# A change to a kernel

A Trainium2 kernel in Tile. Each change is traced through the code before it is run; then its result is given, and at the end why.

## The inputs

From the reference program:

~~~python
D_MODEL = 2048
BATCH = 1
SEQ = 256
DEPTH = 1
DEC_BATCH = 8
DEC_SEQ = 4
PAST_LEN = 2048
PAGE_SIZE = 128
N_MEM = 256
EPS = 1e-6
D_INNER = D_MODEL
SSD_HEAD_DIM = 64
SSD_HEADS = D_INNER // SSD_HEAD_DIM
D_STATE = 128
N_GROUPS = 4
HEADS_PER_GROUP = SSD_HEADS // N_GROUPS
SSD_CONV = 4
CONV_DIM = D_INNER + 2 * N_GROUPS * D_STATE
SSD_CHUNK = 128
GLA_HEADS = 4
GLA_KEY_DIM = D_MODEL // 2
GLA_VAL_DIM = D_MODEL
GLA_HEAD_K = GLA_KEY_DIM // GLA_HEADS
GLA_HEAD_V = GLA_VAL_DIM // GLA_HEADS
GATE_RANK = 16
GATE_TAU = 16.0
GLA_CHUNK = 64
CROSS_HEADS = 4
CROSS_HEAD_DIM = D_MODEL // CROSS_HEADS
FFN_DIM = 5632
FFN_CONV = 3
IN_SIZES = (D_INNER, CONV_DIM, SSD_HEADS, GLA_KEY_DIM, GLA_KEY_DIM, GLA_VAL_DIM, GLA_VAL_DIM, GATE_RANK, D_MODEL, D_MODEL)
IN_DIM = D_INNER + CONV_DIM + SSD_HEADS + 2 * GLA_KEY_DIM + 2 * GLA_VAL_DIM + GATE_RANK + 2 * D_MODEL
kernel_name = "hybrid_ssd_gla_memx_convffn_step"
~~~

The reference program's inputs, by name, type and shape:

~~~text
x_prompt: float32 [1, 256, 2048]
x_sample: float32 [8, 4, 2048]
cache_mem_k: float32 [8, 256, 4, 512]
cache_mem_v: float32 [8, 256, 4, 512]
state_ssd_conv: float32 [8, 3, 3072]
state_ssd: float32 [8, 32, 64, 128]
state_gla: float32 [8, 4, 256, 512]
state_ffn_conv: float32 [8, 2, 11264]
mem_prompt: float32 [1, 256, 2048]
norm_mix: float32 [2048]
w_in: float32 [2048, 15408]
ssd_conv_w: float32 [4, 3072]
ssd_conv_b: float32 [3072]
ssd_dt_bias: float32 [32]
ssd_A_log: float32 [32]
ssd_D: float32 [32]
ssd_norm: float32 [2048]
w_ssd_out: float32 [2048, 2048]
w_gla_gate: float32 [16, 1024]
b_gla_gate: float32 [1024]
gla_norm: float32 [512]
w_gla_out: float32 [2048, 2048]
w_mix_out: float32 [2048, 2048]
norm_cross: float32 [2048]
norm_mem: float32 [2048]
w_cq: float32 [2048, 2048]
w_ck: float32 [2048, 2048]
w_cv: float32 [2048, 2048]
w_co: float32 [2048, 2048]
norm_ffn: float32 [2048]
w_up: float32 [2048, 11264]
ffn_conv_w: float32 [3, 11264]
ffn_conv_b: float32 [11264]
w_down: float32 [5632, 2048]
norm_final: float32 [2048]
~~~

## The kernel

This version passes the check below. Parts that the changes do not touch are left out, as marked.

~~~python
from contextlib import ExitStack
import concourse.bass as bass
import concourse.tile as tile
from concourse import mybir
from concourse._compat import with_exitstack
from concourse.masks import make_identity
F32 = mybir.dt.float32
F32R = mybir.dt.float32r
I32 = mybir.dt.int32
ACT = mybir.ActivationFunctionType
ALU = mybir.AluOpType
AX = mybir.AxisListType
PSUM = bass.MemoryType.PSUM
P = 128
D = 2048
KT = D // P
SEQ = 256
NB = 8
NL = 4
NS = NB * NL
T = SEQ + NS
# ... lines 22 to 28 left out
RB = 3
# ... lines 30 to 34 left out
def hybrid_step(ctx: ExitStack, tc: tile.TileContext, I: dict, O: list):
    nc = tc.nc
    (y_p, y_s, o_pconv, o_pssd, o_pgla, o_pffn, o_pmk, o_pmv, o_sconv, o_sssd, o_sgla, o_sffn) = O
    V, S, G = nc.vector, nc.scalar, nc.gpsimd
    MM, TR = nc.tensor.matmul, nc.tensor.transpose
    def pool(name, bufs=1, **kw):
        return tc.tile_pool(name=name, bufs=bufs, reuse_waits="tile", **kw)
    const = ctx.enter_context(pool("const"))
    wp = ctx.enter_context(pool("wp"))
    big = ctx.enter_context(pool("big"))
    dram = ctx.enter_context(tc.tile_pool(name="dram", bufs=1, space=bass.MemoryType.DRAM))
    ps = ctx.enter_context(tc.tile_pool(name="ps", bufs=1, space=PSUM))
    def acc_tile():
        return ps.tile([P, 512], F32, tag="acc", bufs=4, name="acc")
    def mm_tile():
        return ps.tile([P, 512], F32, tag="mm", bufs=3, name="mm")
# ... lines 51 to 53 left out
    make_identity(nc, ident)
    ones = const.tile([P, P], F32, name="ones")
    V.memset(ones, 1.0)
# ... lines 57 to 63 stand in the diff
        V.tensor_tensor(fold4, fold4, ident[:, q * NS:(q + 1) * NS], ALU.add)
    vcol = const.tile([P, 116], F32, name="vcol")
    scw = const.tile([P, 96], F32, name="scw")
# ... lines 67 to 69 left out
    dcol = const.tile([P, KT], F32, name="dcol")
    dtb = const.tile([32, 1], F32, name="dtb")
    alog = const.tile([32, 1], F32, name="alog")
# ... lines 73 to 87 stand in the diff
        while late:
            late.pop(0)()
    def proj_w(load, ncol, X, nk, cons, N=T):
        nt = (ncol + P - 1) // P
        accs = [acc_tile() for _ in range(nt)]
        for k0 in range(0, nk, 4):
            kn = min(4, nk - k0)
            raw = load(k0, kn)
            for s0 in range(0, kn, 2):
                hi, lo = wsplit(raw[:, s0:s0 + 2, :])
                for j in range(nt):
                    m = min(P, ncol - j * P)
                    a = accs[j][0:m, 0:N]
                    cs = slice(j * P, j * P + m)
# ... lines 102 to 113 left out
    def proj(w, c0, ncol, X, nk, cons, row0=0):
        def load(k0, kn):
            return wload(w[row0 + k0 * P:row0 + (k0 + kn) * P, c0:c0 + ncol].rearrange("(k p) n -> p k n", p=P))
        return proj_w(load, ncol, X, nk, cons)
    def run(*gens):
        for g in gens:
            for _ in g:
                pass
# ... lines 122 to 124 left out
    def weave(main, bg, n_main, n_bg):
        done = 0
        for i, _ in enumerate(main):
            while done < (i + 1) * n_bg // n_main:
                if next(bg, STOP) is STOP:
                    break
                done += 1
        run(bg)
    def split_from(hi, lo, src, scale):
        S.activation(hi, src, ACT.Identity, scale=scale)
        V.scalar_tensor_tensor(lo, src, scale, hi, ALU.mult, ALU.subtract)
    def split(hi, lo, src):
        S.copy(hi, src)
        V.tensor_tensor(lo, src, hi, ALU.subtract)
    def diag(blk, src):
        f = blk.rearrange("p b t -> p (b t)")
        V.tensor_copy(bass.AP(f.tensor, f.offset, [list(f.ap[0]), [NS + NL, NB], [1, NL]]),
                      src.rearrange("p (b l) -> p b l", l=NL))
# ... lines 143 to 146 left out
    def halves(alloc, name):
        ts = [alloc(f"{name}{i}") for i in range(2)]
        def at(k, n=None):
            t, o = ts[k // 8], k % 8
            if n is None:
                return t[:, o, :], t[:, 8 + o, :]
            return t[:, o:o + n, :], t[:, 8 + o:8 + o + n, :]
# ... lines 154 to 159 stand in the diff
        S.activation(r, r, ACT.Exp, scale=-0.5)
        return r
    p1_cm = pool("p1")
    p1 = p1_cm.__enter__()
    causal = p1.tile([P, P], F32, name="causal")
    G.affine_select(causal, ones, pattern=[[1, P]], compare_op=ALU.is_ge, fill=0.0, base=0, channel_multiplier=-1)
# ... lines 166 to 168 left out
    bsel = p1.tile([NS, NB, NL], F32, name="bsel")
    G.affine_select(bsel, ones[0:NS, 0:NS], pattern=[[-4, NB], [0, NL]], compare_op=ALU.is_ge, fill=0.0, base=0,
                    channel_multiplier=1)
    G.affine_select(bsel, bsel, pattern=[[4, NB], [0, NL]], compare_op=ALU.is_ge, fill=0.0, base=3, channel_multiplier=-1)
# ... lines 173 to 201 left out
    mg_d = dram.tile([P, KT, T], F32, name="mg_d")
    x_d = dram.tile([P, KT, T], F32, name="x_d")
    h_d = dram.tile([P, KT, T], F32, name="h_d")
    X = halves(bigr, "xn")
    with pool("p0") as p0:
# ... lines 207 to 212 left out
        G.affine_select(smask, causal[0:NS, 0:NS], pattern=[[-4, NB], [0, NL]], compare_op=ALU.is_ge, fill=0.0, base=0,
# ... lines 214 to 216 left out
        gm_f = p0.tile([P, P], F32, name="gm_f")
        G.affine_select(gm_f, causal, pattern=[[-64, 2], [0, 64]], compare_op=ALU.is_ge, fill=0.0, base=0,
                        channel_multiplier=1)
# ... lines 220 to 230 stand in the diff
            for i in range(2):
                TR(a[:, i * P:(i + 1) * P], mt[:, i, k * P:(k + 1) * P], ident)
            split_from(mn_hi[:, k, :], mn_lo[:, k, :], a[:, 0:SEQ], gmem[:, k:k + 1])
        mss = p0.tile([P, 2, 4], F32, name="mss")
# ... lines 235 to 248 stand in the diff
                        yield wsplit(raw[:, k:k + 1, :])
            accs = [acc_tile() for _ in range(2)]
            ws = feed()
            ready = [next(ws) for _ in range(3)] if prep is not None else []
            for kk in range(KT):
                w_ = next(ws, None)
                if w_ is not None:
                    ready.append(w_)
                hi, lo = ready.pop(0)
                for m in range(2):
                    ms_ = slice(m * P, (m + 1) * P)
                    MM(accs[m], mn_hi[:, kk, ms_], hi[:, 0, :], start=(kk == 0), stop=False)
                    MM(accs[m], mn_lo[:, kk, ms_], hi[:, 0, :], start=False, stop=False)
                for m in range(2):
# ... lines 263 to 268 stand in the diff
            G.dma_start(out=dst[0, :, hd, :].rearrange("(m p) d -> p m d", p=P), in_=t)
        def prep_mem(kk):
            if kk == 0:
                a = mm_tile()
                TR(a[:, 0:KT], mrow, ident[0:KT, 0:KT])
                V.tensor_copy(gmem, a[:, 0:KT])
            mem_prep(kk)
            if kk % 2:
# ... lines 277 to 290 stand in the diff
        xs = p0.tile([P, D], F32, name="xs")
        G.memset(xs, 0.0)
        xts = [xp[:, 0, :], xp[:, 1, :], xs]
        G.dma_start(out=dtb, in_=I["ssd_dt_bias"].unsqueeze(1))
        G.dma_start(out=alog, in_=I["ssd_A_log"].unsqueeze(1))
        r = 0
        for nm, n in names:
            G.dma_start(out=vrow[r:r + n, :], in_=I[nm].rearrange("(t p) -> t p", p=P))
# ... lines 299 to 301 left out
        G.dma_start(out=crow, in_=I["ssd_conv_w"].rearrange("k (t p) -> (k t) p", p=P))
        drow = p0.tile([P, 2 * KT], F32, name="drow")
        G.dma_start(out=drow, in_=I["ssd_D"].unsqueeze(0).to_broadcast([P, 2 * KT]))
        srow = p0.tile([96, 6, P], F32, name="srow")
        for q in range(6):
            G.dma_start(out=srow[:, q, :], in_=I["state_ssd_conv"].rearrange("b k c -> (b k) c")[
                :, q * 512:(q + 1) * 512].rearrange("r (t p) -> t r p", p=P))
        G.dma_start(out=xs[0:NS], in_=I["x_sample"].rearrange("b l d -> (b l) d"))
        for i in range(2):
            G.dma_start(out=xp[:, i, :], in_=I["x_prompt"][0, i * P:(i + 1) * P, :])
        def x_norm():
            sp4 = p0.tile([P, 3, 4], F32, name="sp4")
            ss = p0.tile([P, 3], F32, name="ss")
            for i in (2, 0, 1):
                for q in range(4):
                    junk = p0.tile([P, 512], F32, name="junk")
# ... lines 318 to 325 stand in the diff
            TR(a[:, 128:224], crow, ident[0:96, 0:96])
            yield
            V.tensor_copy(vcol[:, 0:r], a[:, 0:r])
# ... lines 329 to 381 left out
        def dt_load(k0, kn):
            raw = wp.tile([P, kn, 112], F32, tag="raw", bufs=RB, name="raw")
# ... lines 384 to 459 left out
    pa = pa_cm.__enter__()
    def a4(name):
        return pa.tile([P, 4, T], F32, tag="a4", bufs=4, name=name)
    def b2(name):
        return pa.tile([P, 512], F32, tag="b2", bufs=10, name=name)
    def r2(name):
        return pa.tile([P, 512], F32R, tag="r2", bufs=3, name=name)
    def c4(shape, name):
        return pa.tile(shape, F32, tag="c4", bufs=6, name=name)
    def e2(name):
        return pa.tile([P, 2, T], F32, tag="e2", bufs=7, name=name)
    def th_tile():
        return pa.tile([P, T], F32, tag="th", bufs=2, name="th")
    def conv_cache(cache, *ch0):
        a = mm_tile()
        TR(a[0:108, 0:P], cache.rearrange("p w c t -> p (w c t)"), ident)
# ... lines 476 to 485 stand in the diff
        S.activation(out, a, ACT.Identity, scale=scw[:, 72 + ct:73 + ct], bias=vcol[:, cb_o + ct:cb_o + ct + 1])
        S.copy(sp[:, :, 3:7], a[:, SEQ:T].rearrange("p (b l) -> p b l", l=NL))
        S.copy(cache[:, 0:3], a[:, SEQ - 3:SEQ])
        S.copy(cache[:, 3:27].rearrange("p (b k) -> p b k", k=3),
               a[:, SEQ:T].rearrange("p (b l) -> p b l", l=NL)[:, :, 1:NL])
        G.tensor_copy(sp[:, :, 0:3], scst[:, ct, :].rearrange("p (b k) -> p b k", k=3))
        outs = out[:, SEQ:T].rearrange("p (b l) -> p b l", l=NL)
        for k in range(3):
            s = 3 - k
            w = scw[:, 24 * k + ct:24 * k + ct + 1]
            V.scalar_tensor_tensor(out[:, s:SEQ], a[:, 0:SEQ - s], w, out[:, s:SEQ], ALU.mult, ALU.add)
# ... lines 497 to 504 left out
        S.activation(th, a, ACT.Tanh, scale=0.5)
# ... lines 506 to 511 left out
    def stack_r(dst, src):
        S.copy(dst, src)
        for q in (1, 3):
            rows = slice(q * NS, (q + 1) * NS)
# ... lines 516 to 523 left out
        for j2 in range(2):
# ... lines 525 to 528 left out
        late.append(lambda cache=cache: conv_cache(cache, 512 * g))
# ... lines 530 to 540 left out
        for j2 in range(2):
# ... lines 542 to 549 left out
    def ssd_scan(g, xsT, sz):
        bT, cT = bc[0, g], bc[1, g]
        h0 = 8 * g
        abs_, sins = [], []
        def load_decay(q):
            ab = e2("ab")
            G.dma_start(out=ab, in_=acum_d[h0 + 2 * q:h0 + 2 * q + 2, :].partition_broadcast(P))
            abs_.append(ab)
        load_decay(0)
        load_decay(1)
        mab = pa.tile([P, 2, NS], F32, tag="mab", bufs=1, name="mab")
# ... lines 561 to 572 stand in the diff
            MM(a[:, t0:t0 + n], bT[:, t0:t0 + n] if i < 2 else bsr[:, 0, :], cT[:, t0:t0 + n], start=True, stop=True)
        cm = b2("cm").rearrange("p (c n) -> p c n", n=P)
        cbm, btok = cm[:, 0:2, :], cm[:, 2:4, :]
        cbs = pa.tile([P, NS], F32, tag="cbs", bufs=1, name="cbs")
# ... lines 577 to 589 left out
        for i in range(2):
# ... lines 591 to 599 left out
            wx.append(weighted(wtok[:, i, h0:h0 + 8], "wx"))
            if i == 0:
                wx0l = weighted(wtok[:, 3, h0:h0 + 8], "wx0l")
# ... lines 603 to 605 left out
        st0 = b2("st0")
        S.copy(st0, a)
        yield
        a = mm_tile()
        for t in range(4):
            MM(a[:, t * P:(t + 1) * P], wx0l[:, t * P:(t + 1) * P], btok[:, 0, :], start=True, stop=False)
# ... lines 612 to 619 stand in the diff
        for u in range(3):
            if u < 2:
                m = c4([P, 4, SEQ], "m")
                ea = b2("ea").rearrange("p (r n) -> p r n", n=P)
                for w in range(2):
                    ab, rr = abs_[2 * u + w], slice(2 * w, 2 * w + 2)
                    for r in range(2):
                        h = h0 + 4 * u + 2 * w + r
                        for c in range(2):
                            S.activation(m[:, 2 * w + r, c * P:(c + 1) * P], ab[:, r, c * P:(c + 1) * P], ACT.Relu,
                                         scale=-1.0, bias=tokc[:, c, 32 + h:33 + h])
                    S.activation(ea[:, rr], ab[:, :, P:SEQ], ACT.Exp)
# ... lines 632 to 639 left out
            if prev is not None:
                uu, pm, pea = prev
                a = mm_tile()
                for w in range(2):
                    o = w * SEQ
                    for s in range(3):
                        for e in range(2):
                            q = 2 * w + e
                            hs = slice((4 * uu + q) * 64, (4 * uu + q + 1) * 64)
                            rows = slice(64 * e, 64 * e + 64)
                            if s == 0:
                                MM(a[rows, o:o + P], xdt[0][:, hs], pm[:, q, 0:P], start=True, stop=True)
                            elif s == 1:
                                MM(a[rows, o + P:o + SEQ], xdt[1][:, hs], pm[:, q, P:SEQ], start=True, stop=False)
                            else:
                                MM(a[rows, o + P:o + SEQ], st0[:, hs], pea[:, q, :], start=False, stop=True)
                for w in range(2):
                    tt = 2 * uu + w
                    tmp = th_tile()
                    V.scalar_tensor_tensor(tmp[:, 0:SEQ], xsT[:, tt, 0:SEQ], dcol[:, 4 * g + tt:4 * g + tt + 1],
                                           a[:, w * SEQ:(w + 1) * SEQ], ALU.mult, ALU.add)
                    V.tensor_tensor(sz[:, tt, 0:SEQ], tmp[:, 0:SEQ], sz[:, tt, 0:SEQ], ALU.mult)
# ... lines 662 to 669 stand in the diff
            S.activation(mss[:, r, :], mab[:, r, :], ACT.Relu, scale=-1.0, bias=acs[:, 2 * g + r:2 * g + r + 1])
        S.activation(mss, mss, ACT.Exp, scale=-1.0)
        V.tensor_tensor(mss, mss, cbs.unsqueeze(1).to_broadcast([P, 2, NS]), ALU.mult)
# ... lines 673 to 676 left out
        xds = b2("xds")
        V.tensor_tensor(heads(xds), heads(a), hb(dtbd[:, h0:h0 + 8], P), ALU.mult)
        wxs = b2("wxs")
        V.tensor_tensor(heads(wxs), heads(a), hb(wtok[:, 2, h0:h0 + 8], P), ALU.mult)
# ... lines 681 to 695 left out
        for q in range(NB // 2):
            sin = sins[q]
# ... lines 698 to 701 left out
            for e in range(2):
# ... lines 703 to 705 left out
                st = b2("st")
# ... lines 707 to 709 left out
            for t2 in range(2):
# ... lines 711 to 718 left out
                for t in (2 * t2, 2 * t2 + 1):
                    for e in range(2):
                        o = (t - 2 * t2) * 256 + e * P
                        b = 2 * q + e
                        sl_ = sin[:, e, t * P:(t + 1) * P]
# ... lines 724 to 733 stand in the diff
            q, c = slice(NS * r, NS * r + NS), slice(256 * r, 256 * r + 256)
            V.tensor_tensor(ys[q, c], ys[q, c], ysa[0][q, c], ALU.add)
        us = b2("us").rearrange("p (t l) -> p t l", l=P)[:, :, 0:NS]
# ... lines 737 to 741 left out
        V.tensor_tensor(us, us, a[:, 0:4 * NS].rearrange("p (t l) -> p t l", l=NS), ALU.add)
        V.tensor_tensor(sz[:, :, SEQ:T], us, sz[:, :, SEQ:T], ALU.mult)
        yield
        acc = pa.tile([P, T], F32, tag="sq", bufs=1, name="sqa")
        for t in range(4):
            if t == 0:
                S.activation(acc, sz[:, t, :], ACT.Square)
            else:
                s = th_tile()
                S.activation(s, sz[:, t, :], ACT.Square)
                V.tensor_tensor(acc, acc, s, ALU.add)
        yield
# ... lines 754 to 761 stand in the diff
        if n % 2 == 0:
            pairs.append(big.tile([P, KT, T], F32R, tag="bigf", bufs=1, name="un"))
        un = pairs[-1][:, 8 * (n % 2):8 * (n % 2) + 8, :]
# ... lines 765 to 769 left out
        fin.append(un)
    def mo_tile(name):
        return pa.tile([P, 2, T], F32, tag="mo", bufs=4, name=name)
    def out_proj(n, take, j2s=range(KT // 2)):
        w = I["w_ssd_out"] if n < 2 else I["w_gla_out"]
        for j2 in j2s:
            yield from proj(w, 256 * j2, 256, paired(pairs[n]), 8, take(j2), row0=1024 * (n % 2))
    def to_dram(dst, j2, fn):
        m = []
        def cons(j, a):
            if j == 0:
                m.append(mo_tile("mo"))
            fn(m[0][:, j, :], a)
# ... lines 783 to 785 left out
    def gate(o, dst, j2s):
        for j2 in j2s:
            yield from proj(I["w_in"], o + 256 * j2, 256, X, KT,
                            to_dram(dst, j2, lambda m, a: S.activation(m, a, ACT.Tanh, scale=0.5)))
    def first_half(n, dst):
        return out_proj(n, lambda j2: to_dram(dst, j2, lambda m, a: S.copy(m, a)))
    def gated_a():
        got = []
# ... lines 794 to 810 stand in the diff
        yield from out_proj(1, take)
    def gla_proj(h, out):
        vT, sr = a4("vT"), a4("sr")
        for j2 in range(2):
            def consv(j, a, j2=j2):
                S.copy(vT[:, 2 * j2 + j, :], a)
            yield from proj(I["w_in"], O_V + 512 * h + 256 * j2, 256, X, KT, consv)
        for j2 in range(2):
            def consr(j, a, j2=j2):
                silu2(a, sr[:, j2 * 2 + j, :])
            yield from proj(I["w_in"], O_R + 512 * h + 256 * j2, 256, X, KT, consr)
        eb, qe, ke, kd = e2("eb"), e2("qe"), e2("ke"), e2("kd")
        kde = pa.tile([P, 2, 2, 64], F32, tag="kde", bufs=1, name="kde")
        gw = b2("gw")[:, 0:256]
        for q in (1, 2, 3):
            G.dma_start(out=gw[32 * q:32 * q + 16], in_=I["w_gla_gate"][:, 256 * h:256 * h + 256])
# ... lines 827 to 868 left out
        for _ in proj(I["w_in"], O_K + 256 * h, 256, X, KT, consk):
# ... lines 870 to 873 left out
    def gla_scan(h, eb, qe, ke, kd, kde, vT, sr):
        sq = pa.tile([P, T], F32, tag="sq", bufs=1, name="sqa")
        sins = []
        def load_state(b):
            sin = c4([P, 2, 512], "sin")
            G.dma_start(out=sin, in_=I["state_gla"][b, h].rearrange("(k p) v -> p k v", p=P))
            sins.append(sin)
# ... lines 881 to 900 left out
        for i, (t0, n) in enumerate(TOK):
# ... lines 902 to 927 left out
        vst = r2("vst")
# ... lines 929 to 964 left out
        for b in range(4):
            load_state(b)
        yield
        osa = la_tile()
        MM(osa, atsl, vst, start=True, stop=False)
        for q in range(2):
            for k in (1, 0):
                for j in (3, 2, 1, 0):
                    b = 4 * q + j
                    MM(osa[NS * j:NS * j + NS, :], qdm[:, k, b, :], sins[b][:, k, :], start=False, stop=(q == 1 and k == 0))
            yield
            for b in range(4 * q, 4 * q + 4):
# ... lines 977 to 986 stand in the diff
                if b + 4 < NB:
                    load_state(b + 4)
        os_ = b2("os")
        S.copy(os_, osa)
# ... lines 991 to 996 left out
        yield from finish(sr, sq, rg, False)
# ... lines 998 to 1005 left out
        for _ in range(n):
# ... lines 1007 to 1009 left out
    run(start(0))
    ga = gate(O_GA, ga_d, range(KT // 2))
    gb = gate(O_GB, gb_d, range(KT // 2 - 1))
    for n in range(8):
# ... lines 1014 to 1019 left out
        elif n < 4:
            parts = [nxt, steps(ga, 16 if n == 0 else 24)]
# ... lines 1022 to 1027 stand in the diff
    def bigr2(name):
        return pb.tile([P, KT, T], F32R, tag="bigr2", bufs=2, name=name)
    mx = halves(bigr2, "mx")
# ... lines 1031 to 1033 left out
    def load_b(j2):
        ts = [pc.tile([P, 2, T], F32, tag="mbg", bufs=9, name=x) for x in ("mb", "mg", "gb")]
        for t, d in zip(ts, (mb_d, mg_d, gb_d)):
            if j2 < 7 or d is not gb_d:
                G.dma_start(out=t, in_=d[:, 2 * j2:2 * j2 + 2, :])
        gated.append(ts)
    order = [7] + list(range(7))
    for j2 in order[:3]:
# ... lines 1042 to 1059 left out
        G.dma_start(out=m, in_=x_d[:, 2 * j2:2 * j2 + 2, :])
        hx.append(m)
    for j2 in range(3):
        load_x(j2)
    run(out_proj(3, gated_b, order))
    def sq_add(acc, ht, t):
        if t == 0:
            S.activation(acc, ht, ACT.Square)
        else:
            sq = pb.tile([P, T], F32, tag="sq", bufs=2, name="sq")
            S.activation(sq, ht, ACT.Square)
            V.tensor_tensor(acc, acc, sq, ALU.add)
    def added(ht, t, a, gcol, out, acc):
        V.tensor_tensor(ht, a, ht, ALU.add)
# ... lines 1074 to 1081 stand in the diff
    acc = pb.tile([P, T], F32, tag="sqa", bufs=1, name="sqa")
    for j2 in range(KT // 2):
        def cons(j, a, j2=j2):
            added(hx[j2][:, j, :], 2 * j2 + j, a, vec("norm_cross"), hn, acc)
        run(proj(I["w_mix_out"], 256 * j2, 256, mx, KT, cons))
        G.dma_start(out=h_d[:, 2 * j2:2 * j2 + 2, :], in_=hx[j2])
        if j2 + 3 < KT // 2:
            load_x(j2 + 3)
    rst.append(acc)
# ... lines 1091 to 1096 left out
    def k4(name):
        return px.tile([P, 4, 256], F32, tag="k4", bufs=4, name=name)
# ... lines 1099 to 1105 left out
    qsm = px.tile([P, 4, NS], F32, name="qsm")
# ... lines 1107 to 1128 left out
        S.activation(out, src, ACT.Exp, scale=SC, bias=mx[0:n], accum_out=sm[0:n])
# ... lines 1130 to 1146 left out
    rc = []
    def q_proj(hd):
        qp = []
# ... lines 1150 to 1172 stand in the diff
        vq = big.tile([P, 4, 2, 512], F32, tag="bigf", bufs=1, name="vq")
        def rows():
            while loads and len(got) < 4:
                got.append(mem_rows(*loads.pop(0)))
            return got.pop(0)
        a = mm_tile()
        for e in range(4):
            for i in (3, 2, 1, 0):
                MM(a[32 * i:32 * i + 32, e * P:(e + 1) * P], ident[:, 32 * e:32 * e + 32], qsm.rearrange("p d t -> p (d t)"),
                   start=True, stop=True)
        for i in range(4):
            r = slice(32 * i, 32 * i + 32)
            for q in range(2):
# ... lines 1186 to 1206 stand in the diff
        for d2 in range(2):
            a = transpose_half(kp, d2)
            split(kh[:, 2 * d2:2 * d2 + 2, :], kl[:, 2 * d2:2 * d2 + 2, :], a)
            yield
        for q in range(2):
            for half in range(2):
                scores(q, half)
# ... lines 1214 to 1220 stand in the diff
        prs = []
        for l in range(2):
            a = mm_tile()
            ls = slice(l * P, (l + 1) * P)
            for d in range(4):
                qh, ql = (x[:, d % 2, ls] for x in qps[hd][d // 2])
# ... lines 1227 to 1282 left out
        for d in range(4):
# ... lines 1284 to 1289 left out
            split(*(x[:, 0:SEQ] for x in co(4 * hd + d)), a[:, 0:SEQ])
            yield
        os_ = k4("os").rearrange("p d m -> p (d m)")[:, 0:512]
        S.copy(os_, osa)
# ... lines 1294 to 1297 left out
        split(*(x[:, :, SEQ:T] for x in co(4 * hd, 4)),
              a[:, 0:4 * NS].rearrange("p (d l) -> p d l", l=NS))
        yield
    res = {}
# ... lines 1302 to 1308 stand in the diff
    px_cm.__exit__(None, None, None)
    pf = ctx.enter_context(pool("pf"))
# ... lines 1311 to 1315 left out
    for j2 in range(KT // 2):
        G.dma_start(out=h[:, 2 * j2:2 * j2 + 2, :], in_=h_d[:, 2 * j2:2 * j2 + 2, :])
    acc = pb.tile([P, T], F32, tag="sqa", bufs=1, name="sqa")
# ... lines 1319 to 1321 left out
    for i in range(5):
        src = I["ffn_conv_w"][i] if i < 3 else I["ffn_conv_b"] if i == 3 else I["norm_final"]
        G.dma_start(out=frow[0:88 if i < 4 else KT, i, :], in_=src.rearrange("(t p) -> t p", p=P))
    crows = I["state_ffn_conv"].rearrange("b k c -> (b k) c").rearrange("r (i q t p) -> i t r q p", i=2, t=4, p=P)
    for i in range(2):
        for t in range(4):
            r0 = 64 * i + 16 * t
# ... lines 1329 to 1343 left out
    run(*wo[:5])
    late.append(ffn_cols)
# ... lines 1346 to 1355 stand in the diff
        V.tensor_tensor(u, a[:, 0:SEQ], rf[0][:, 0:SEQ], ALU.mult)
        V.tensor_tensor(sp[:, :, 2:6], a[:, SEQ:T].rearrange("p (b l) -> p b l", l=NL),
                        rf[0][:, SEQ:T].rearrange("p (b l) -> p b l", l=NL), ALU.mult)
        w2, wb = fcol[:, 2, ct:ct + 1], fcol[:, 3, ct:ct + 1]
        S.activation(out[:, 0:SEQ], u, ACT.Identity, scale=w2, bias=wb)
        S.copy(cache[:, 0:2], u[:, SEQ - 2:SEQ])
        S.copy(cache[:, 2:18].rearrange("p (b k) -> p b k", k=2), sp[:, :, 4:6])
        outs = out[:, SEQ:T].rearrange("p (b l) -> p b l", l=NL)
        V.tensor_scalar(outs, sp[:, :, 2:6], w2, wb, ALU.mult, ALU.add)
        for k in range(2):
            s = 2 - k
            V.scalar_tensor_tensor(outs, sp[:, :, k:k + 4], fcol[:, k, ct:ct + 1], outs, ALU.mult, ALU.add)
            V.scalar_tensor_tensor(out[:, s:SEQ], u[:, 0:SEQ - s], fcol[:, k, ct:ct + 1], out[:, s:SEQ], ALU.mult, ALU.add)
    def ffn_caches(todo):
        a = mm_tile()
        for i, (ch0, cache) in enumerate(todo):
            TR(a[0:72, i * P:(i + 1) * P], cache.rearrange("p c t -> p (c t)"), ident)
        n = len(todo)
        st = pf.tile([72, 4, P], F32, tag="fcs", bufs=2, name="fcs")
        S.copy(st[:, 0:n].rearrange("r n p -> r (n p)"), a[0:72, 0:n * P])
        for i, (ch0, cache) in enumerate(todo):
# ... lines 1377 to 1380 left out
    def ffn_up(b0, n):
        pr = bigr2("pr")
        todo = []
        for q0 in range(b0, b0 + n, 4):
            st = fst[:, q0 // 4]
            ca = pf.tile([P, 18, 4], F32, tag="fca", bufs=3, name="fca")
            cg = pf.tile([P, 18, 4], F32, tag="fcg", bufs=3, name="fcg")
            for j2 in range(2):
# ... lines 1389 to 1392 left out
                def consg(j, a, j2=j2, av=av, st=st):
# ... lines 1394 to 1398 left out
                    kk = q0 - b0 + t
                    split(pr[:, kk, :], pr[:, BLK + kk, :], gv)
                c0 = (q0 + 2 * j2) * P
# ... lines 1402 to 1407 left out
    facc = pf.tile([P, T], F32, name="facc")
# ... lines 1409 to 1413 left out
        for j2 in range(KT // 2):
# ... lines 1415 to 1424 left out
    sql = pf.tile([P, T], F32, name="sql")
# ... lines 1426 to 1433 left out
    rows = [(0, slice(0, P)), (P, slice(0, P)), (T - P, slice(P - NS, P))]
    def tail_rows(t):
        for i, (t0, r) in enumerate(rows):
            if t % 4 == 0:
                ybank[i] = mm_tile()
            TR(ybank[i][:, (t % 4) * P:(t % 4 + 1) * P], h[:, t, t0:t0 + P], ident)
            if t % 4 == 3 and t < KT - 1:
                q = t // 4
                (S.copy if i != 1 else V.tensor_copy)(yrow[i][r, q * 512:(q + 1) * 512], ybank[i][r, :])
    pend = None
    for i, (b0, n) in enumerate(blocks):
        pr = ffn_up(b0, n)
        if pend is not None:
            ffn_down(*pend, False)
        pend = (b0, n, pr)
    ffn_down(*pend, True)
# ... lines 1450 to 1460 stand in the diff
        src = yrow[i][r, c0:c1] if c1 <= 1536 else ybank[i][r, 0:512]
        if eng is S:
            S.activation(yrow[i][r, c0:c1], src, ACT.Identity, scale=fr[r, i:i + 1])
        else:
            V.tensor_scalar(yrow[i][r, c0:c1], src, fr[r, i:i + 1], None, ALU.mult)
    def store(i, c0, c1):
        t0, r = rows[i]
        dst = y_p[0, t0:t0 + P, :] if i < 2 else y_s.rearrange("b l d -> (b l) d")
# ... lines 1469 to 1476 stand in the diff
    scaled(V, 2, 0, 1536)
    scaled(S, 2, 1536, 2048)
    store(2, 0, 2048)
_INS = ['x_prompt', 'x_sample', 'cache_mem_k', 'cache_mem_v', 'state_ssd_conv', 'state_ssd', 'state_gla',
        'state_ffn_conv', 'mem_prompt', 'norm_mix', 'w_in', 'ssd_conv_w', 'ssd_conv_b', 'ssd_dt_bias', 'ssd_A_log',
# ... lines 1482 to 1486 left out
def kernel(**inputs):
# ... lines 1488 to 1493 left out
    arrays, ins = {}, {}
    for name in _INS:
        a = _np.ascontiguousarray(inputs[name])
        arrays[f"in_{name}_dram"] = a
        ins[name] = nc.dram_tensor(f"in_{name}_dram", a.shape, _mybir.dt.from_np(a.dtype), kind="ExternalInput").ap()
# ... lines 1499 to 1504 left out
~~~

## The check

Each version is built for the chip and then run in the instruction-level simulator with its race detector on. The run must end, and the outputs must be finite and agree with the reference within bounds. A version can fail by a data race, a semaphore race, a deadlock, NaN or inf, wrong values, a read of memory that it has not written, or a refusal by the build. The simulator fills memory that was never written with NaN and refuses most reads of bytes that still belong to an earlier tile. Tile gives a tile its slot at its first write; tiles of one tag take their slots in the order in which the code first writes them, while other ready work may be reordered; a deadlock over slots is found when the kernel is built. The race detector takes semaphore waits and drains, with what follows from them, as order. Queue order serves between TensorE's matmuls and transposes, except in the row-tile case below; on another engine it does not order a compute instruction's write after an earlier compute instruction's read, whatever the distance. It also counts as data races, when nothing orders them, two engines on one PSUM bank and 32-partition quadrant, reads included; two matmuls from different row tiles of one tiling mode into one bank and quadrant; and two Pool instructions in which different Q7 cores both read or both write the same 16 partitions, the cores being counted from each operand's start partition. A wait on an engine's compute instruction covers its earlier compute instructions. Most reads of SBUF or PSUM bytes last written under another tensor's name are refused, padding included.

## Change 1, to the kernel above

~~~diff
--- before.py
+++ after.py
@@ -57,7 +57,7 @@
     epsc = const.tile([P, 3], F32, name="epsc")
     V.memset(epsc[:, 0:1], EPS)
     V.memset(epsc[:, 1:2], 4.0 * EPS)
-    S.copy(epsc[:, 2:3], epsc[:, 0:1])
+    S.activation(epsc[:, 2:3], epsc[:, 0:1], ACT.Sqrt)
     fold4 = const.tile([P, NS], F32, name="fold4")
     V.tensor_tensor(fold4, ident[:, 0:NS], ident[:, NS:2 * NS], ALU.add)
     for q in (2, 3):
@@ -73,15 +73,33 @@
     def vec(name):
         o, n = vofs[name]
         return vcol[:, o:o + n]
+    last_lo = [None]
     def wsplit(raw):
         hi = wp.tile(list(raw.shape), F32R, tag="whi", bufs=WB, name="whi")
         S.copy(hi, raw)
         lo = wp.tile(list(raw.shape), F32R, tag="wlo", bufs=WB, name="wlo")
-        V.tensor_tensor(lo, raw, hi, ALU.subtract)
+        last_lo[0] = V.tensor_tensor(lo, raw, hi, ALU.subtract)
         return hi, lo
+    asked, ready_out = [], []
+    def behind(raw_dma):
+        for w in ready_out:
+            w[0] -= 1
+        if asked or (ready_out and ready_out[0][0] <= 0):
+            with tc.issue_after(raw_dma.ins):
+                if asked:
+                    asked.pop(0)()
+                if ready_out and ready_out[0][0] <= 0:
+                    ready_out.pop(0)[1]()
+    def store_later(n, fn):
+        ready_out.append([n, fn])
+    def drain():
+        while asked:
+            asked.pop(0)()
+        while ready_out:
+            ready_out.pop(0)[1]()
     def wload(src):
         raw = wp.tile([P, src.shape[1], src.shape[2]], F32, tag="raw", bufs=RB, name="raw")
-        nc.sync.dma_start(out=raw, in_=src)
+        behind(nc.sync.dma_start(out=raw, in_=src))
         return raw
     late = []
     def flush():
@@ -154,6 +172,13 @@
         return at
     def paired(u):
         return lambda k: (u[:, k % 4 + k // 4 * 8, :], u[:, 4 + k % 4 + k // 4 * 8, :])
+    def summed(tile, sq):
+        hl = [tile(x) for x in ("sqh", "sql")]
+        split(*hl, sq)
+        a = mm_tile()
+        for i in range(2):
+            MM(a[:, 0:T], ones.bitcast(F32R), hl[i], start=(i == 0), stop=(i == 1))
+        return a
     def rstd_from(pl, ssq, n, four=False):
         r = pl.tile([P, T], F32, tag="rstd", bufs=1, name="rstd")
         S.activation(r, ssq, ACT.Ln, scale=1.0 / n, bias=epsc[:, 1:2] if four else epsc[:, 0:1])
@@ -220,11 +245,11 @@
         V.tensor_copy(gmask, gm_f)
         vrow = p0.tile([P, P], F32, name="vrow")
         mrow = p0.tile([KT, P], F32, name="mrow")
+        mt = p0.tile([P, 2, D], F32, tag="rows", name="mt")
+        def mem_load(eng, c0, c1):
+            eng.dma_start(out=mt[:, :, c0:c1], in_=I["mem_prompt"][0, :, c0:c1].rearrange("(i p) c -> p i c", p=P))
+        mem_load(S, 0, 256)
         S.dma_start(out=mrow, in_=I["norm_mem"].rearrange("(t p) -> t p", p=P))
-        mt = p0.tile([P, 2, D], F32, tag="rows", name="mt")
-        def mem_load(q):
-            for cs in ([slice(0, 256), slice(256, 512)] if q == 0 else [slice(q * 512, (q + 1) * 512)]):
-                nc.sync.dma_start(out=mt[:, :, cs], in_=I["mem_prompt"][0, :, cs].rearrange("(i p) c -> p i c", p=P))
         gmem = p0.tile([P, KT], F32, name="gmem")
         def mem_prep(k):
             a = acc_tile() if k % 2 else mm_tile()
@@ -235,14 +260,19 @@
         mrs = p0.tile([P, 2], F32, name="mrs")
         def mem_proj(w, hd, dst, prep=None):
             def feed():
-                if prep is not None:
-                    mem_load(0)
                 for k0 in range(0, KT, 2):
-                    raw = wload(w[k0 * P:(k0 + 2) * P, 512 * hd:512 * hd + 512].rearrange("(k p) n -> p k n", p=P))
+                    src = w[k0 * P:(k0 + 2) * P, 512 * hd:512 * hd + 512].rearrange("(k p) n -> p k n", p=P)
+                    if prep is not None and k0 == 0:
+                        raw = wp.tile([P, 2, 512], F32, tag="raw", bufs=RB, name="raw")
+                        nc.sync.dma_start(out=raw[:, 0:1, :], in_=src[:, 0:1, :])
+                        nc.sync.dma_start(out=raw[:, 1:2, :], in_=src[:, 1:2, :])
+                        mem_load(nc.sync, 256, 512)
+                    else:
+                        raw = wload(src)
                     if prep is not None and k0 in (2, 4):
-                        mem_load(k0 // 2)
+                        mem_load(nc.sync, 256 * k0, 256 * k0 + 512)
                         if k0 == 4:
-                            mem_load(3)
+                            mem_load(nc.sync, 1536, 2048)
                     for k in range(2):
                         if prep is not None:
                             prep(k0 + k)
@@ -263,6 +293,10 @@
                     ms_ = slice(m * P, (m + 1) * P)
                     MM(accs[m], mn_hi[:, kk, ms_], lo[:, 0, :], start=False, stop=(kk == KT - 1))
                 yield
+            if prep is not None:
+                V.tensor_reduce(mrs, mss, AX.X, ALU.add)
+                S.activation(mrs, mrs, ACT.Sqrt, scale=1.0 / D, bias=epsc[:, 0:1])
+                V.reciprocal(mrs, mrs)
             t = p0.tile([P, 2, 512], F32, tag="mp", bufs=2, name="mp")
             for m in range(2):
                 S.activation(t[:, m, :], accs[m], ACT.Identity, scale=mrs[:, m:m + 1])
@@ -277,14 +311,10 @@
                 sq = p0.tile([P, 512], F32, name="junk")
                 i, q = kk // 2 % 2, kk // 4
                 S.activation(sq, mt[:, i, q * 512:(q + 1) * 512], ACT.Square, accum_out=mss[:, i, q:q + 1])
-            if kk == KT - 1:
-                V.tensor_reduce(mrs, mss, AX.X, ALU.add)
-                S.activation(mrs, mrs, ACT.Ln, scale=1.0 / D, bias=epsc[:, 0:1])
-                S.activation(mrs, mrs, ACT.Exp, scale=-0.5)
         with tc.manual_schedule(engines={mybir.EngineType.PE, mybir.EngineType.Activation, mybir.EngineType.DVE,
                                         mybir.EngineType.SP}):
             wm = mm_tile()
-            for _ in range(9):
+            for _ in range(8):
                 MM(wm[:, 0:P], ones, ones, start=True, stop=True)
             run(mem_proj(I["w_ck"], 0, o_pmk, prep_mem))
         xp = p0.tile([P, 2, D], F32, tag="rows", name="xp")
@@ -318,8 +348,8 @@
                     S.activation(junk, xts[i][:, q * 512:(q + 1) * 512], ACT.Square, accum_out=sp4[:, i, q:q + 1])
                     yield
             V.tensor_reduce(ss, sp4, AX.X, ALU.add)
-            S.activation(ss, ss, ACT.Ln, scale=1.0 / D, bias=epsc[:, 0:1])
-            S.activation(ss, ss, ACT.Exp, scale=-0.5)
+            S.activation(ss, ss, ACT.Sqrt, scale=1.0 / D, bias=epsc[:, 0:1])
+            V.reciprocal(ss, ss)
             yield
             a = mm_tile()
             TR(a[:, 0:r], vrow[0:r, :], ident[0:r, 0:r])
@@ -476,10 +506,12 @@
         st = pa.tile([P, P], F32, tag="cst", bufs=2, name="cst")
         S.copy(st[0:108], a[0:108, 0:P])
         n = cache.shape[3]
-        for w, c0 in enumerate(ch0):
-            r = 27 * n * w
-            for o, r0, r1 in ((o_pconv[0], r, r + 3 * n), (o_sconv.rearrange("b k c -> (b k) c"), r + 3 * n, r + 27 * n)):
-                nc.sync.dma_start(out=o[:, c0:c0 + n * P].rearrange("k (t p) -> k t p", p=P), in_=st[r0:r1])
+        def put():
+            for w, c0 in enumerate(ch0):
+                r = 27 * n * w
+                for o, r0, r1 in ((o_pconv[0], r, r + 3 * n), (o_sconv.rearrange("b k c -> (b k) c"), r + 3 * n, r + 27 * n)):
+                    nc.sync.dma_start(out=o[:, c0:c0 + n * P].rearrange("k (t p) -> k t p", p=P), in_=st[r0:r1])
+        store_later(4, put)
     def conv_silu(ct, a, out, cache):
         cb_o = vofs["ssd_conv_b"][0]
         sp = pa.tile([P, NB, 8], F32, tag="sp", bufs=3, name="sp")
@@ -561,12 +593,12 @@
         for r in range(4):
             G.dma_start(out=mab[r * NS:(r + 1) * NS],
                         in_=acum_d[h0:h0 + 8, SEQ:T].rearrange("(a r) t -> r a t", r=4)[r].partition_broadcast(NS))
-        def load_state(q):
-            sin = c4([P, 2, 512], "sin")
+        for q in range(NB // 2):
+            sins.append(c4([P, 2, 512], "sin"))
             for e in range(2):
-                G.dma_start(out=sin[:, e, :].rearrange("p (t n) -> p t n", n=P),
-                            in_=I["state_ssd"][2 * q + e, h0:h0 + 8].rearrange("(t e) x n -> (e x) t n", e=2))
-            sins.append(sin)
+                asked.append(lambda q=q, e=e: nc.sync.dma_start(
+                    out=sins[q][:, e, :].rearrange("p (t n) -> p t n", n=P),
+                    in_=I["state_ssd"][2 * q + e, h0:h0 + 8].rearrange("(t e) x n -> (e x) t n", e=2)))
         bsr = rep4(bT[:, SEQ:T].unsqueeze(1), "bsr")
         a = mm_tile()
         for i, (t0, n) in enumerate(TOK):
@@ -612,8 +644,8 @@
             MM(a[:, t * P:(t + 1) * P], wx[1][:, t * P:(t + 1) * P], btok[:, 1, :], start=False, stop=True)
         sf = b2("sf")
         S.copy(sf, a)
-        nc.sync.dma_start(out=o_pssd[0, h0:h0 + 8].rearrange("(t e) x n -> (e x) t n", e=2),
-                          in_=sf.rearrange("p (t n) -> p t n", n=P))
+        store_later(3, lambda: nc.sync.dma_start(out=o_pssd[0, h0:h0 + 8].rearrange("(t e) x n -> (e x) t n", e=2),
+                                                 in_=sf.rearrange("p (t n) -> p t n", n=P)))
         yield
         mss = pa.tile([P, 2, NS], F32, tag="mss", bufs=1, name="mss")
         prev = None
@@ -662,8 +694,6 @@
             if u < 2:
                 prev = (u, m, ea)
             yield
-        load_state(0)
-        load_state(1)
         xsr = rep4(xsT[:, :, SEQ:T], "xsr")
         diag(cdm, cT[:, SEQ:T])
         for r in range(2):
@@ -724,10 +754,9 @@
                         V.scalar_tensor_tensor(sl_, sl_, elcol[:, 4 * g + t, b:b + 1], a[:, o:o + P], ALU.mult, ALU.add)
                 yield
             for e in range(2):
-                nc.sync.dma_start(out=o_sssd[2 * q + e, h0:h0 + 8].rearrange("(t e) x n -> (e x) t n", e=2),
-                                  in_=sin[:, e, :].rearrange("p (t n) -> p t n", n=P))
-            if q + 2 < NB // 2:
-                load_state(q + 2)
+                store_later(2, lambda q=q, e=e: nc.sync.dma_start(
+                    out=o_sssd[2 * q + e, h0:h0 + 8].rearrange("(t e) x n -> (e x) t n", e=2),
+                    in_=sins[q][:, e, :].rearrange("p (t n) -> p t n", n=P)))
         ys = b2("ys")
         V.tensor_tensor(heads(ys), heads(ysi[0]), hb(eas[:, h0:h0 + 8], P), ALU.mult)
         for r in range(2):
@@ -754,8 +783,7 @@
         yield from finish(sz, acc, vec("ssd_norm")[:, 4 * g:4 * g + 4], True)
     fin, pairs = [], []
     def finish(u, sq, gcol, four):
-        ssq = mm_tile()
-        MM(ssq[:, 0:T], ones, sq, start=True, stop=True)
+        ssq = summed(lambda x: pa.tile([P, 512], F32R, tag="b2", bufs=10, name=x)[:, 0:T], sq)
         rstd = rstd_from(pa, ssq[:, 0:T], 512, four)
         yield
         n = len(fin)
@@ -794,17 +822,18 @@
         def load(j2):
             ts = [mo_tile("ma"), mo_tile("ga")]
             for t, d in zip(ts, (ma_d, ga_d)):
-                G.dma_start(out=t, in_=d[:, 2 * j2:2 * j2 + 2, :])
+                asked.append(lambda t=t, d=d: nc.sync.dma_start(out=t, in_=d[:, 2 * j2:2 * j2 + 2, :]))
             got.append(ts)
         load(0)
         load(1)
+        yield
         def take(j2):
             def cons(j, a):
                 m, g = got[j2]
                 V.tensor_tensor(m[:, j, :], a, m[:, j, :], ALU.add)
                 V.scalar_tensor_tensor(m[:, j, :], g[:, j, :], 1.0, m[:, j, :], ALU.add, ALU.mult)
                 if j == 1:
-                    nc.sync.dma_start(out=mg_d[:, 2 * j2:2 * j2 + 2, :], in_=m)
+                    asked.insert(0, lambda: nc.sync.dma_start(out=mg_d[:, 2 * j2:2 * j2 + 2, :], in_=m))
                     if j2 + 2 < KT // 2:
                         load(j2 + 2)
             return cons
@@ -977,10 +1006,11 @@
                 sin = sins[b]
                 kb = pa.tile([P, 256], F32R, tag="kb", bufs=2, name="kb")
                 V.tensor_scalar(kb, kst, bmask[:, b:b + 1], None, ALU.mult)
+                up = [mm_tile() for _ in range(2)]
                 for k in range(2):
-                    a = mm_tile()
-                    MM(a, kb[:, k * P:(k + 1) * P], vst, start=True, stop=True)
-                    V.scalar_tensor_tensor(sin[:, k, :], sin[:, k, :], eb[:, k, SEQ + 4 * b + 3:SEQ + 4 * b + 4], a,
+                    MM(up[k], kb[:, k * P:(k + 1) * P], vst, start=True, stop=True)
+                for k in range(2):
+                    V.scalar_tensor_tensor(sin[:, k, :], sin[:, k, :], eb[:, k, SEQ + 4 * b + 3:SEQ + 4 * b + 4], up[k],
                                            ALU.mult, ALU.add)
                     yield
                 nc.sync.dma_start(out=o_sgla[b, h].rearrange("(k p) v -> p k v", p=P), in_=sin)
@@ -1022,6 +1052,7 @@
         else:
             parts = [nxt, steps(gb, 8)] if n == 5 else [steps(gb, 48)]
         weave(chain(*parts), scan, N_MAIN[n], N_BG[n])
+    drain()
     pa_cm.__exit__(None, None, None)
     p1_cm.__exit__(None, None, None)
     pb = ctx.enter_context(pool("pb"))
@@ -1074,8 +1105,7 @@
         split_from(*out(t), ht, gcol[:, t:t + 1])
         sq_add(acc, ht, t)
     def rstd_of():
-        ssq = mm_tile()
-        MM(ssq[:, 0:T], ones, rst.pop(), start=True, stop=True)
+        ssq = summed(lambda x: pb.tile([P, T], F32R, tag="sq", bufs=2, name=x), rst.pop())
         return rstd_from(pb, ssq[:, 0:T], D)
     rst = []
     hn = halves(bigr, "hn")
@@ -1150,23 +1180,27 @@
         qps.append(qp)
         for j2 in range(2):
             def cons(j, a, j2=j2):
-                if not rc:
-                    rc.append(rstd_of())
                 if j == 0:
                     qp.append((q2("qh"), q2("ql")))
                 d = 2 * j2 + j
                 qs = px.tile([P, T], F32, tag="qs", bufs=2, name="qs")
                 V.tensor_tensor(qs, a, rc[0], ALU.mult)
                 split(qp[j2][0][:, j, :], qp[j2][1][:, j, :], qs[:, 0:SEQ])
-                G.tensor_copy(qsm[:, d, :], qs[:, SEQ:T])
+                S.copy(qsm[:, d, :], qs[:, SEQ:T])
             yield from proj(I["w_cq"], 512 * hd + 256 * j2, 256, hn, KT, cons)
-    def mem_rows(src, name):
+    def mem_rows(src, name, eng=G):
         t = x4(name)
-        G.dma_start(out=t, in_=src.rearrange("(p m) d -> p m d" if name == "kc" else "(m p) d -> p m d", p=P))
+        eng.dma_start(out=t, in_=src.rearrange("(p m) d -> p m d" if name == "kc" else "(m p) d -> p m d", p=P))
         return t
+    def turn(kc, b):
+        t = k4("kT").rearrange("p d m -> p (d m)")
+        V.transpose(t, kc.rearrange("p s d -> p (s d)"))
+        return t.rearrange("p (s x c) -> p x s c", s=2, c=32)
     def attend(hd):
         loads = [(I["cache_mem_k"][b, :, hd, :], "kc") for b in range(NB)]
         loads.insert(4, (o_pmk[0, :, hd, :], "kp"))
+        if hd == 0:
+            loads = loads[4:]
         loads.append((o_pmv[0, :, hd, :], "vp"))
         loads += [(I["cache_mem_v"][b, :, hd, :], "vc") for b in range(4, NB)]
         got = []
@@ -1186,21 +1220,18 @@
                 S.copy(xq[r, :, :, 32 * q + 4 * i:32 * q + 4 * i + 4],
                        a[r].rearrange("p (x q j l) -> p q x j l", q=2, j=4, l=NL)[:, q])
         ssc = la_tile()
-        kT = []
-        def turn(b):
-            kc = rows()
-            t = k4("kT").rearrange("p d m -> p (d m)")
-            V.transpose(t, kc.rearrange("p s d -> p (s d)"))
-            kT.append(t.rearrange("p (s x c) -> p x s c", s=2, c=32))
-            if b < 4:
-                G.dma_start(out=vq[:, b], in_=I["cache_mem_v"][b, :, hd, :].rearrange("(m p) d -> p m d", p=P))
+        kT = list(turned) if hd == 0 else []
+        def load_v(b):
+            G.dma_start(out=vq[:, b], in_=I["cache_mem_v"][b, :, hd, :].rearrange("(m p) d -> p m d", p=P))
         def scores(q, half):
             for x in range(8 * half, 8 * half + 8):
                 for j in (3, 2, 1, 0):
                     MM(ssc[NS * j:NS * j + NS, 0:64], xq[:, x, j, 16 * q:16 * q + 32], kT[4 * q + j][:, 4 * (x % 4) + x // 4],
                        start=(q == 0 and x == 0), stop=(q == 1 and x == 15))
         for b in range(4):
-            turn(b)
+            if hd:
+                kT.append(turn(rows(), b))
+            load_v(b)
             yield
         kp = rows()
         kh, kl = r4("kTh"), r4("kTl")
@@ -1214,7 +1245,7 @@
                 yield
             if q == 0:
                 for b in range(4, NB):
-                    turn(b)
+                    kT.append(turn(rows(), b))
                     yield
         mxl = px.tile([P, 1], F32, tag="mx", bufs=3, name="mxl")
         V.tensor_reduce(mxl, ssc[:, 0:64], axis=AX.X, op=ALU.max)
@@ -1302,7 +1333,19 @@
     def out_cons(j2):
         return lambda j, a: added(res["h"][:, 2 * j2 + j, :], 2 * j2 + j, a, vec("norm_ffn"), res["hf"], res["acc"])
     wo = [proj(I["w_co"], 256 * j2, 256, co, KT, out_cons(j2)) for j2 in range(KT // 2)]
-    run(q_proj(0))
+    late.append(lambda: rc.append(rstd_of()))
+    first = []
+    for b in range(4):
+        asked.append(lambda b=b: first.append(mem_rows(I["cache_mem_k"][b, :, 0, :], "kc", nc.sync)))
+    turned = []
+    def ahead():
+        for i in range(12):
+            yield
+        for b in range(4):
+            with tc.issue_after(last_lo[0].ins):
+                turned.append(turn(first[b], b))
+            yield
+    weave(q_proj(0), ahead(), 16, 16)
     for hd in range(4):
         main = q_proj(hd + 1) if hd < 3 else chain(steps(wo[0], 6), steps(wo[1], 6))
         weave(main, attend(hd), 16 if hd < 3 else 12, 28)
@@ -1346,10 +1389,9 @@
     run(*wo[5:])
     rst.append(acc)
     rf = []
+    late.append(lambda: rf.append(rstd_of()))
     store = []
     def ffn_conv(ct, a, out, st, cache):
-        if not rf:
-            rf.append(rstd_of())
         u = pf.tile([P, SEQ], F32, tag="fu", bufs=3, name="fu")
         sp = pf.tile([P, NB, 6], F32, tag="fsp", bufs=4, name="fsp")
         G.tensor_copy(sp[:, :, 0:2], st.rearrange("p (b k) -> p b k", k=2))
@@ -1450,11 +1492,15 @@
     late.pop(0)()
     a = acc_tile()
     fr = pf.tile([P, 3], F32, name="fr")
+    b = acc_tile()
     for i, (t0, _) in enumerate(rows):
-        MM(a[:, i:i + 1], facc[:, t0:t0 + P], ones[:, 0:1], start=True, stop=False)
-        MM(a[:, i:i + 1], sql[:, t0:t0 + P], ones[:, 0:1], start=False, stop=True)
+        MM(b[:, i:i + 1], facc[:, t0:t0 + P], ones[:, 0:1], start=True, stop=True)
+    V.tensor_copy(fr, b[:, 0:3])
+    for i, (t0, _) in enumerate(rows):
+        MM(a[:, i:i + 1], sql[:, t0:t0 + P], ones[:, 0:1], start=True, stop=True)
     flush()
-    S.activation(fr, a[:, 0:3], ACT.Sqrt, scale=1.0 / D, bias=epsc[:, 0:1])
+    V.tensor_tensor(fr, a[:, 0:3], fr, ALU.add)
+    S.activation(fr, fr, ACT.Sqrt, scale=1.0 / D, bias=epsc[:, 0:1])
     V.reciprocal(fr, fr)
     def scaled(eng, i, c0, c1):
         r = rows[i][1]
@@ -1469,8 +1515,10 @@
         nc.sync.dma_start(out=dst[:, c0:c1], in_=yrow[i][r, c0:c1])
     for i in range(2):
         scaled(V, i, 0, 512)
+        if i == 0:
+            store(i, 0, 512)
         scaled(S, i, 512, 1024)
-        store(i, 0, 1024)
+        store(i, 512 if i == 0 else 0, 1024)
         scaled(V, i, 1024, 1536)
         scaled(S if i == 0 else V, i, 1536, 2048)
         store(i, 1024, 2048)
~~~

### Trace

1. Hunks in order.
- `epsc[:, 2:3]` becomes a Sqrt on ScalarE.
- `last_lo`, `asked`, `ready_out`, `behind`, `store_later` and `drain` are new, and `wload` calls `behind`.
- `summed` is new: an F32R hi/lo split, with `ones.bitcast(F32R)` as stationary operand and one `mm` tile.
- `mt` is loaded partly from ScalarE, the first `raw` comes in two DMAs, and `mrs` uses Sqrt plus reciprocal after the loop. There are 8 warm-up matmuls, and `ss` likewise.
- `conv_cache`, `sf` and `o_sssd` stores go through `store_later`. The state loads (tag `c4`, 6 slots) go through `asked`.
- `finish` and `rstd_of` use `summed` (tags `b2` and `sq`).
- `gated_a`: loads of `ma` and `ga` (tag `mo`, 4 slots) and the `mg_d` store go through `asked`.
- The gla update takes two `mm` tiles at once.
- `drain()` runs before `pa` closes.
- `q_proj`, `turn`, `attend` and `ahead` move the first four key tiles forward. `rf` and `rc` come from `late`.
- `fr` is summed from two banks, and the last stores are split.

2. Start. `epsc[:, 2:3]` is written from column 0, which `V.memset` wrote just before under the same tile. In `mem_proj`, the special first load writes `raw[:, 0:1]` and `raw[:, 1:2]`, so both k rows are present before `wsplit`. `mt` columns: 0-256 (ScalarE), 256-512 (k0=0), 512-1024 (k0=2), 1024-1536 (k0=4), then 1536-2048. `prep(4)` first reads column 512, loaded at k0=2. `prep(8)` reads column 1024 and `prep(12)` column 1536, both loaded at k0=4. Coverage holds.

3. `mrs` now follows the kk loop. Are all 8 `mss` columns written by then? Each odd kk gives i = kk//2 % 2 and q = kk//4. From kk=1 (0,0), through kk=7 (1,1), to kk=15 (1,3), all eight pairs appear. The generator has run `prep(15)` before kk=15 is consumed. The reciprocal then follows the Sqrt through one tile, which Tile tracks.

4. `summed`. `split` writes hi and lo completely over `[P, T]` with T=288. The two matmuls are start/stop over one bank: 288 fp32 are 1152 bytes of 2048. `ones` was written with 1.0 under its own name, and a bitcast keeps that name. The value 1.0 has an empty mantissa, so any narrower reading leaves it alone. In `rstd_of`, `sqh` and `sql` take both `sq` slots, and neither needs a third. The Trainium skill does not say more about such a view.

5. The deferral rule: `behind` runs once per `wload` and executes `asked.pop(0)()`, exactly one entry. A deferred load exists for Tile only from that call on. Any instruction traced earlier that reads the destination finds no write before it. Each consumer therefore needs a count of pops against demands.

6. ssd state. Eight loads enter at the scan's start, and `sins[q]` is read after the decay and chunk work. A `w_in` projection of 256 columns with nk=16 does ceil(16/4) = 4 wloads, so two such projections serve all eight. The weave counts are left out, so this is not settled, though a whole group's projection runs beside the scan.

7. `gated_a` supply. `out_proj(1, take)` calls `proj(w, 256 * j2, 256, paired(pairs[n]), 8, take(j2), ...)`. Inside, `for k0 in range(0, nk, 4)` with nk=8 gives k0=0 and 4: 2 wloads, so 2 pops per j2.

8. `gated_a` demand. `load(0)` and `load(1)` leave at best the queue [ma0, ga0, ma1, ga1]. Each `cons` with j==1 does `asked.insert(0, store)` and then, if `j2 + 2 < KT // 2`, `load(j2 + 2)`, which appends two. That is 3 entries per such j2 against 2 pops.

9. First trips, with nothing else loading weights in between. j2=0 pops ma0 and ga0, and its cons reads both, written. Queue: [st0, ma1, ga1, ma2, ga2]. j2=1 pops st0 and ma1. Its cons then executes `V.scalar_tensor_tensor(m[:, j, :], g[:, j, :], 1.0, ...)` with g = ga1, whose load still stands at the head of the queue. `ga1` has no write at all.

10. Does the new `yield` after `load(1)` help? Suppose another projection's wloads run at that yield and pop all four loads. Then j2=0 pops nothing, and afterwards the queue is [st0, ma2, ga2]. j2=1 pops st0 and ma2, and its cons reads tile pair 1, loaded. Queue: [st1, ga2, ma3, ga3]. j2=2 pops st1 and ga2, and its cons is served. Queue: [st2, ma3, ga3, ma4, ga4]. j2=3 pops st2 and ma3, and its cons reads `ga3`, unwritten. The yield moves the failure from j2=1 to j2=3.

11. Could a later cons close the gap? The call of `cons` is in left-out lines. Before cons j the queue must have given 2(j+1) loads plus j stores, 3j+2 pops, against 2j+2 supplied. The lack is j, reaching 7 at j2=7. A delay by one projection adds only 2. The background scan beside it, `gla_scan`, loads from GpSimd and calls no `wload` in its printed lines. Only repeated interleaving with another weight stream would cover it. The lines composing `parts` for this n are left out, and the visible pattern chains generators one after another.

12. `drain()` stands after the whole loop, too late for these reads. Before the change `load` issued its DMAs at once, so the write always preceded the read. Tile's ordering cannot help, since it tracks a write already traced; a later DMA into ga1 becomes a write after the read.

13. gla update: `up` holds two of three `mm` slots while both products are read, a demand that fits. `sins[b]` is updated in place after the `osa` reads, as the printed order has it.

14. `q_proj(0)` with `ahead`: four `asked` key loads, one per wload. `ahead` spends 12 yields first, and weave 16:16 puts `turn(first[0])` at about main step 13. A wload comes every two steps if a yield follows each pair of k tiles, so about 6 or 7 have gone and all four loads are present. `last_lo[0]` is set by then. `turned` fills four entries before `attend(0)`, whose `loads[4:]` starts at `kp`, matching `kp = rows()`.

15. Tail. `fr` is copied from bank b, then added to bank a. The VectorE add has one PSUM tensor input and one SBUF input, within the PSUM rule of the Trainium skill's PSUM page. `y_p` columns 0-512 and 512-1024 are each stored after their scaling.

16. Weighing. The count in `gated_a` fails on every schedule, because trace order decides it, unless hidden interleaving supplies at least seven more pops spread along the loop. The `ga` tile is read with nothing written to it, so the forecast is a read of memory never written. A build refusal or a slot deadlock from the same read is the lesser alternative.

Verdict before the run: it reads memory that it has not written, or goes out of bounds (chance of passing: 14 in 100).

### Result

The version read memory that it had not written, or went out of bounds.

~~~text
RuntimeError: Attempt to read data for sbuf tensor ga_9713 (id: 1595) accessed memory that's potentially conflicting with
  - mo_9431 (line 800, id: 1551)
~~~

## Trying a fix

Steps 8 and 9 found it: `ga_9713` is a `ga` tile read before its queued load is traced. `mo_9431`, from `mo_tile` (line 800), last wrote those bytes, which likely makes it `ga1`. A repair must issue each pair before its `cons` reads, keeping queue order.

~~~diff
--- before.py
+++ after.py
@@ -823,6 +823,7 @@
             ts = [mo_tile("ma"), mo_tile("ga")]
             for t, d in zip(ts, (ma_d, ga_d)):
-                asked.append(lambda t=t, d=d: nc.sync.dma_start(out=t, in_=d[:, 2 * j2:2 * j2 + 2, :]))
+                asked.append(lambda t=t, d=d: sent.append(nc.sync.dma_start(out=t, in_=d[:, 2 * j2:2 * j2 + 2, :])))
             got.append(ts)
+        sent = []
         load(0)
         load(1)
@@ -830,4 +831,6 @@
         def take(j2):
             def cons(j, a):
+                while len(sent) < 2 * j2 + 2:
+                    asked.pop(0)()
                 m, g = got[j2]
                 V.tensor_tensor(m[:, j, :], a, m[:, j, :], ALU.add)
~~~

Before pair j2 is read, the loop traces the queue until 2 * j2 + 2 loads stand, so both tiles have their write. The store of each `m` stays ahead of the loads that reuse its slot, and the four `mo` slots still hold two pairs. The queue cannot run empty there. Remaining risks are a slot or queue cycle from the extra SP transfers, and a later fault in the deferred stores or the tail that this error hid. Chance of passing: 77 in 100.

The patched version passed the check.

The pass confirms that every pair is traced before its reader in `gated_a`; the patched version was not run on a chip. The pass does not show that the tile was `ga1`: that rests on left-out lines. The patch cures the fault and keeps the queue. It gives up part of the placement behind weight loads, since a lagging entry goes out just before its reader. `sins[q]` has no such guard and could be given one.

## Why change 1 failed

Tile orders a read only after a write already traced, and an entry in `asked` is no write until it is popped. Creating a tile and appending it to `got` therefore protects nothing. Before the change `load` issued both DMAs with `G.dma_start` at once, so each write was traced before the `cons` that read it. A chip would be harmed, since the code puts the read ahead of the DMA and stale bytes would enter the gated sum (not run).

The trace in hindsight. The forecast was right. Steps 7 to 9 decided it: two pops against three entries per j2. Steps 10, 11 and 16 rested on the left-out composition of `parts` and could not fix the failing trip. The failing run settles that hidden interleaving did not cover the deficit. The doubt of step 6 about the ssd state loads is closed for this check, because the patched version passed with those loads unchanged.

To carry over. When loads are moved into a queue served at a fixed rate per weight load, count the entries added per trip, stores put in front included, against the pops before each consumer, because Tile orders a read only after a write already traced.
